# A change to a kernel

A Trainium2 kernel in Tile for eight cores. Each change is traced through the code before it is run; then its result is given, and at the end why.

## The inputs

From the reference program:

~~~python
D_MODEL = 2048
BATCH = 1
SEQ = 256
DEPTH = 1
GDN_HEADS = 8
GDN_HEAD_DIM = 128
GDN_WIDTH = GDN_HEADS * GDN_HEAD_DIM
CONV_WIDTH = 4
GDN_CHUNK = 64
MOBA_HEADS = 8
MOBA_HEAD_DIM = 128
MOBA_WIDTH = MOBA_HEADS * MOBA_HEAD_DIM
MOBA_BLOCK = 256
MOBA_TOPK = 3
MOBA_QCHUNK = 128
NORM_EPS = 1e-6
NEG_INF = -1e30
SPLITS = (3 * GDN_WIDTH, GDN_WIDTH, GDN_HEADS, GDN_HEADS, 3 * MOBA_WIDTH, MOBA_WIDTH, D_MODEL, D_MODEL)
IN_WIDTH = 3 * GDN_WIDTH + GDN_WIDTH + 2 * GDN_HEADS + 3 * MOBA_WIDTH + MOBA_WIDTH + 2 * D_MODEL
kernel_name = "hybrid_gdn_moba_gated_merge"
_drawn_inputs = setup_float32
def setup_float32(seed: int = 0) -> dict:
    key = jax.random.key(0)
    ks = jax.random.split(key, 12)
    f32 = jnp.float32
    x = jax.random.normal(ks[0], (BATCH, SEQ, D_MODEL), f32)
    pre_norm_w = 1.0 + 0.05 * jax.random.normal(ks[1], (DEPTH, D_MODEL), f32)
    w_in = jax.random.normal(ks[2], (DEPTH, D_MODEL, IN_WIDTH), f32) * (D_MODEL ** -0.5)
    conv_w = jax.random.normal(ks[3], (DEPTH, CONV_WIDTH, 3 * GDN_WIDTH), f32) * (CONV_WIDTH ** -0.5)
    a_log = jnp.log(jax.random.uniform(ks[4], (DEPTH, GDN_HEADS), f32, minval=1.0, maxval=16.0))
    dt = jnp.exp(jax.random.uniform(ks[5], (DEPTH, GDN_HEADS), f32, minval=np.log(1e-3), maxval=np.log(1e-1)))
    dt_bias = dt + jnp.log(-jnp.expm1(-dt))
    gdn_norm_w = 1.0 + 0.05 * jax.random.normal(ks[6], (DEPTH, GDN_HEAD_DIM), f32)
    w_branch_a = jax.random.normal(ks[7], (DEPTH, GDN_WIDTH, D_MODEL), f32) * (GDN_WIDTH ** -0.5)
    w_branch_b = jax.random.normal(ks[8], (DEPTH, MOBA_WIDTH, D_MODEL), f32) * (MOBA_WIDTH ** -0.5)
    w_out = jax.random.normal(ks[9], (DEPTH, D_MODEL, D_MODEL), f32) * (D_MODEL ** -0.5)
    post_norm_w = 1.0 + 0.05 * jax.random.normal(ks[10], (DEPTH, D_MODEL), f32)
    return {"x": x, "pre_norm_w": pre_norm_w, "w_in": w_in, "conv_w": conv_w, "a_log": a_log,
            "dt_bias": dt_bias, "gdn_norm_w": gdn_norm_w, "w_branch_a": w_branch_a,
            "w_branch_b": w_branch_b, "w_out": w_out, "post_norm_w": post_norm_w}
def setup_float32(seed=0):
    import zlib
    import numpy as np
    out = dict(_drawn_inputs(seed))
    spreads = {}
    factors = {}
    for name, (base, spread) in spreads.items():
        noise = np.random.default_rng([zlib.crc32(name.encode()), seed]).standard_normal(out[name].shape)
        drawn = base * np.exp(spread * noise) if base else spread * noise
        out[name] = __import__('jax').numpy.asarray(drawn.astype(out[name].dtype))
    for name, factor in factors.items():
        out[name] = (out[name] * factor).astype(out[name].dtype)
    return out
def setup_inputs():
    return {k: jnp.asarray(v).astype(jnp.bfloat16) for k, v in setup_float32(0).items()}
~~~

## The kernel

This version passes the check below.

~~~python
from concourse import mybir
import concourse.bass as bass
from concourse.libnrt import (
    TRN2_NUM_CORES_PER_NODE as NODE,
    PhysicalAddress,
    get_dma_mask_from_physical,
    logical_to_physical_core_id,
)
from concourse.kernels.custom_comms.operand import DstId, remote_transfer
ALU = mybir.AluOpType
ACTF = mybir.ActivationFunctionType
AX = mybir.AxisListType
BF = mybir.dt.bfloat16
F32 = mybir.dt.float32
F16 = mybir.dt.float16
SYNC = mybir.DependencyInfo(mybir.DependencyClass.Sync, mybir.DependencyReason.DATA)
NEG = -1e30
EPS = 1e-6
MESH = ("core_a", "core_b", "hbm")
def input_shard_spec():
    return {
        "w_branch_a": (None, None, MESH),
        "w_branch_b": (None, None, MESH),
        "w_out": (None, None, MESH),
        "post_norm_w": (None, MESH),
        "a_log": (None, MESH),
        "dt_bias": (None, MESH),
    }
def pair_plan(node_id_4):
    phys = [logical_to_physical_core_id(lg, node_id_4, trn_type="TRN2") for lg in range(NODE)]
    out = {}
    for lg, ps in enumerate(phys):
        taken, writes = 0, []
        for pd in phys[lg - lg % 2:lg - lg % 2 + 2]:
            free = get_dma_mask_from_physical(ps, pd) & ~taken
            mine = [e for e in range(16) if free >> e & 1][:8]
            assert len(mine) == 8
            m = sum(1 << e for e in mine)
            taken |= m
            writes.append((pd, m))
        out[ps] = (lg % 2, writes)
    return out
def root_plan(node_id_4):
    phys = [logical_to_physical_core_id(lg, node_id_4, trn_type="TRN2") for lg in range(NODE)]
    out = {}
    for lg, ps in enumerate(phys):
        pd = phys[lg - lg % 8]
        free = get_dma_mask_from_physical(ps, pd)
        mine = [e for e in range(16) if free >> e & 1][:8]
        assert len(mine) == 8
        out[ps] = (lg % 8, pd, sum(1 << e for e in mine))
    return out
def kernel(tc, ins, outs):
    nc = tc.nc
    x = ins["x"][0]
    w_in = ins["w_in"][0].rearrange("(k p) c -> p k c", p=128)
    groups = [list(range(8))]
    pairs = [pair_plan(i) for i in range(2)]
    roots = [root_plan(i) for i in range(2)]
    n_arms = NODE if pairs[0] == pairs[1] and roots[0] == roots[1] else 4 * NODE
    with tc.sbuf_pool(name="sb", bufs=1) as sb, tc.psum_pool(name="ps", bufs=1) as ps, tc.manual_schedule():
        mixer(tc, nc, ins, outs, x, w_in, groups, pairs, roots, n_arms, sb, ps)
def mixer(tc, nc, ins, outs, x, w_in, groups, pairs, roots, n_arms, sb, ps):
    def T(shape, dt, name, **kw):
        return sb.tile(shape, dt, name=name, **kw)
    BUFS = {"tr": 1, "pj": 3, "g": 4}
    def P(shape, tag, name, dt=F32):
        return ps.tile(shape, dt, name=name, tag=tag, bufs=BUFS[tag])
    flying = []
    def load(out, in_, depth=3, eng=nc.sync):
        d = eng.dma_start(out=out, in_=in_)
        if len(flying) >= depth:
            e = flying[-depth]
            tc.add_manual_dep(d.ins, e.ins.name, SYNC, reason="DMA turn")
        flying.append(d)
        return d
    nc.scalar.preload_act_table_set("natural_log_exp_and_others")
    prow = T([16, 128], BF, "prow")
    nc.scalar.dma_start(out=prow[:], in_=ins["pre_norm_w"][0].rearrange("(k p) -> k p", p=128))
    xt = T([128, 2, 2048], BF, "xt")
    xr = x.rearrange("(t p) d -> p t d", p=128)
    def load_x(c, eng):
        load(xt[:, :, c * 512:(c + 1) * 512], xr[:, :, c * 512:(c + 1) * 512], 8, eng)
    load_x(0, nc.sync)
    load_x(1, nc.scalar)
    load_x(2, nc.sync)
    load_x(3, nc.scalar)
    pid = nc.sync.partition_id()
    par = pid % 2
    pc0 = (pid // 2) * 256
    W = {}
    def load_w(name, col, parts, depth=3):
        if name not in W:
            W[name] = T([128, 16, 256], BF, name)
        for q in parts:
            load(W[name][:, 4 * q:4 * q + 4, :], w_in[:, 4 * q:4 * q + 4, bass.ds(col, 256)], depth)
    load_w("w1", pc0 + 1024 + par * 1024, range(4), 8)
    wba = T([128, 16, 16], BF, "wba")
    load(wba[:], w_in[:, :, 4096:4112], 8)
    sc2 = T([1, 2], BF, "sc2")
    nc.sync.dma_start(out=sc2[:, 0:1], in_=ins["a_log"][:, :])
    nc.sync.dma_start(out=sc2[:, 1:2], in_=ins["dt_bias"][:, :])
    load_w("w2", pc0 + par * 3072, range(4), 5)
    load_w("w3", pc0 + 4112 + par * 1024, range(4))
    load_w("w4", pc0 + 4112 + 2048 + par * 1024, range(4))
    load_w("wga", pid * 256 + 8208, range(4))
    wa = T([128, 8, 256], BF, "wa")
    war = ins["w_branch_a"][0].rearrange("(h p) c -> p h c", p=128)
    wb = T([128, 8, 256], BF, "wb")
    wbr = ins["w_branch_b"][0].rearrange("(h p) c -> p h c", p=128)
    load_w("wgb", pid * 256 + 8208 + 2048, range(4))
    for h in range(2):
        load(wa[:, 4 * h:4 * h + 4, :], war[:, 4 * h:4 * h + 4, :])
    for h in range(2):
        load(wb[:, 4 * h:4 * h + 4, :], wbr[:, 4 * h:4 * h + 4, :])
    wo = T([128, 16, 256], BF, "wo")
    wor = ins["w_out"][0].rearrange("(h p) c -> p h c", p=128)
    for h in range(4):
        load(wo[:, h * 4:(h + 1) * 4, :], wor[:, h * 4:(h + 1) * 4, :])
    pnw = T([128, 256], BF, "pnw")
    load(pnw[:], ins["post_norm_w"][:, :].to_broadcast([128, 256]))
    ones_b = T([128, 128], BF, "ones_b")
    nc.gpsimd.memset(ones_b[:], 1.0)
    identb = T([128, 128], BF, "identb")
    nc.gpsimd.affine_select(out=identb[:], in_=ones_b[:], pattern=[[-1, 128]], compare_op=ALU.is_equal,
                            fill=0.0, base=0, channel_multiplier=1)
    ones_f = T([128, 128], F32, "ones_f")
    nc.vector.memset(ones_f[:], 1.0)
    zb = T([128, 128], BF, "zb")
    nc.vector.memset(zb[:], 0.0)
    half_p = T([128, 2], F32, "half_p")
    nc.vector.memset(half_p[:], 0.5)
    half_n = T([128, 2], F32, "half_n")
    nc.vector.memset(half_n[:], -0.5)
    eps2 = T([128, 2], F32, "eps2")
    nc.vector.memset(eps2[:], EPS)
    rows = T([16, 128], BF, "rows")
    nc.vector.memset(rows[:], 0.0)
    rec = [T([128, 2, 260], BF, f"rec{i}") for i in range(4)]
    nc.vector.memset(rec[0][:, :, 0:4], 0.0)
    nc.vector.memset(rec[1][:, :, 0:4], 0.0)
    ev_a = T([128, 8, 256], BF, "ev_a")
    ev_b = T([128, 8, 256], BF, "ev_b")
    ev_m = T([128, 8, 256], BF, "ev_m")
    ev_n = [T([128, 8, 128], BF, f"ev_n{t}") for t in range(2)]
    ev_y = [T([128, 17, 65], F32, f"ev_y{c}") for c in range(2)]
    for e in ev_y:
        nc.vector.memset(e[:, 0:16, :], 0.0)
        nc.vector.memset(e[:, 16:17, :], 4 * EPS)
    pid_v = nc.vector.partition_id()
    warm = P([128, 128], "g", "warm")
    for i in range(19):
        nc.tensor.matmul(warm[:], lhsT=identb[:], rhs=identb[:], start=(i == 0), stop=(i == 18))
    pid_p = nc.gpsimd.partition_id()
    for s in (1, 2, 0):
        nc.gpsimd.dma_start(out=rows[4 * s:4 * s + 4, :],
                            in_=ins["conv_w"][0][:, bass.ds(pid_p * 128 + s * 1024, 128)])
    nc.gpsimd.dma_start(out=rows[12:13, :], in_=ins["gdn_norm_w"][:, :])
    cc_cm = tc.collective(replica_groups=groups, sems=13,
                          shared_outs=[r[:] for r in (*rec, ev_a, ev_b, ev_m, *ev_n, *ev_y)])
    cc = cc_cm.__enter__()
    tri_b = T([128, 128], BF, "tri_b")
    nc.gpsimd.affine_select(out=tri_b[:], in_=ones_b[:], pattern=[[1, 128]], compare_op=ALU.is_ge,
                            fill=0.0, base=0, channel_multiplier=-1)
    m_incl = T([128, 128], BF, "m_incl")
    nc.gpsimd.affine_select(out=m_incl[:], in_=zb[:], pattern=[[-1, 128]], compare_op=ALU.is_ge,
                            fill=NEG, base=0, channel_multiplier=1)
    tri_s = T([128, 128], F32, "tri_s")
    nc.gpsimd.affine_select(out=tri_s[:], in_=ones_f[:], pattern=[[1, 128]], compare_op=ALU.is_gt,
                            fill=0.0, base=0, channel_multiplier=-1)
    bd = T([128, 128], BF, "bd")
    bv = bd[:].rearrange("p (n b) -> p n b", b=16)
    nc.gpsimd.affine_select(out=bv, in_=ones_b[:].rearrange("p (n b) -> p n b", b=16), pattern=[[-16, 8], [0, 16]],
                            compare_op=ALU.is_ge, fill=0.0, base=0, channel_multiplier=1)
    nc.gpsimd.affine_select(out=bv, in_=bv, pattern=[[16, 8], [0, 16]],
                            compare_op=ALU.is_ge, fill=0.0, base=15, channel_multiplier=-1)
    bdc = T([128, 128], BF, "bdc")
    nc.gpsimd.tensor_tensor(bdc[:], ones_b[:], bd[:], ALU.subtract)
    identh = T([128, 128], F16, "identh")
    nc.gpsimd.tensor_copy(identh[:], identb[:])
    pcol = T([128, 16], F32, "pcol")
    ssx = T([128, 3, 2], F32, "ssx")
    junk = T([128, 1024], BF, "junk")
    hT = T([128, 16, 256], BF, "hT")
    def turn(c):
        pt = P([128, 4, 256], "g", f"pt{c}", BF)
        for k in range(4):
            for t in range(2):
                nc.tensor.transpose(pt[:, k, t * 128:(t + 1) * 128],
                                    xt[:, t, (4 * c + k) * 128:(4 * c + k + 1) * 128], identb[:])
        if c == 0:
            ps_r = P([128, 16], "pj", "ps_r", BF)
            nc.tensor.transpose(ps_r[:], prow[:], identb[0:16, 0:16])
            nc.vector.tensor_copy(pcol[:], ps_r[:])
        nc.vector.tensor_tensor(hT[:, 4 * c:4 * c + 4, :], pt[:],
                                pcol[:, 4 * c:4 * c + 4].unsqueeze(2).to_broadcast([128, 4, 256]), ALU.mult)
        if c != 2:
            c0 = min(c, 2)
            for t in range(2):
                nc.scalar.activation(junk[:, 0:(c + 1 - c0) * 512], xt[:, t, c0 * 512:(c + 1) * 512], ACTF.Square,
                                     scale=2048 ** -0.5, accum_out=ssx[:, c0, t:t + 1])
    first = {}
    def sec0(q):
        for j in range(2):
            if j not in first:
                first[j] = P([128, 256], "pj", f"pp0{j}")
            for k in range(4 * q, 4 * q + 4):
                nc.tensor.matmul(first[j][:], lhsT=W["w1"][:, k, j * 128:(j + 1) * 128], rhs=hT[:, k, :],
                                 start=(k == 0), stop=(k == 15))
    turn(0)
    turn(1)
    turn(2)
    turn(3)
    ms = T([128, 2], F32, "ms")
    ms0 = T([128, 2], F32, "ms0")
    nc.gpsimd.tensor_tensor(ms0[:], ssx[:, 0, :], eps2[:], ALU.add)
    ms1 = T([128, 2], F32, "ms1")
    nc.gpsimd.tensor_tensor(ms1[:], ssx[:, 1, :], ms0[:], ALU.add)
    rstd = T([128, 2], F32, "rstd")
    lnm = T([128, 2], F32, "lnm")
    for t in range(2):
        nc.scalar.activation(lnm[:, t:t + 1], ssx[:, 2, t:t + 1], ACTF.Ln, bias=ms1[:, t:t + 1])
    rhl = T([128, 2, 2], BF, "rhl")
    nc.scalar.activation(rhl[:, 0, :], lnm[:], ACTF.Exp, scale=-0.5)
    nc.scalar.activation(rstd[:], lnm[:], ACTF.Exp, scale=-0.5)
    nc.gpsimd.tensor_tensor(rhl[:, 1, :], rstd[:], rhl[:, 0, :], ALU.subtract)
    sec0(0)
    sec0(1)
    sec0(2)
    ps_rb = P([128, 256], "g", "ps_rb")
    for t in range(2):
        for i in range(2):
            nc.tensor.matmul(ps_rb[:, t * 128:(t + 1) * 128], lhsT=rhl[:, i, t:t + 1].to_broadcast([128, 128]),
                             rhs=identb[:], start=(i == 0), stop=(i == 1))
    rbc = T([128, 256], F32, "rbc")
    nc.scalar.copy(rbc[:], ps_rb[:])
    ps_c = P([128, 16], "g", "ps_c", BF)
    nc.tensor.transpose(ps_c[:], rows[:], identb[0:16, 0:16])
    ccol = T([128, 16], F32, "ccol")
    nc.vector.tensor_copy(ccol[:], ps_c[:])
    hw = T([128, 1], F32, "hw")
    nc.vector.tensor_scalar(hw[:], ccol[:, 12:13], 0.5, None, op0=ALU.mult)
    sc2f = T([1, 2], F32, "sc2f")
    nc.vector.tensor_copy(sc2f[:], sc2[:])
    diag = []
    for j in range(4):
        d = T([128, 128], BF, f"dg{j}")
        nc.vector.tensor_scalar(d[:], identb[:], ccol[:, 4 + j:5 + j], None, op0=ALU.mult)
        diag.append(d)
    sec0(3)
    ps_s = P([128, 2], "g", "ps_s")
    nc.tensor.matmul(ps_s[:], lhsT=ones_f[0:1, :], rhs=sc2f[:], start=True, stop=True)
    negA = T([128, 1], F32, "negA")
    nc.scalar.activation(negA[:], ps_s[:, 0:1], ACTF.Exp)
    sec = [T([128, 2, 256], BF, f"sec{i}") for i in range(4)]
    def swap(i):
        for arm in tc.SwitchCoreId([mybir.EngineType.Pool], n=n_arms):
            me, writes = pairs[arm.node_id_4 & 1][arm.pa.phys]
            tr = []
            for j, (dst, mask) in enumerate(writes):
                pa = PhysicalAddress.from_phys(dst)
                tr.append(remote_transfer(dst_ids=[DstId(rid=pa.rid, pnc=pa.pnc)], dma_engine_mask=mask,
                                          remote_sem=cc.sems[i].sem, src=sec[i][:, j, :],
                                          dst=rec[i][:, me, 4:260]))
            cc.remote_dma_fused(tr)
        cc.wait_inc(cc.sems[i], 16, acquire=[rec[i][:]])
    def gather(i, dst, src):
        inc = cc.remote_dma_broadcast_einops(dst[:], src[:], remote_sem=cc.sems[i], repeat="R p f -> S p R f")
        cc.wait_inc(cc.sems[i], inc, acquire=[dst[:]])
    for j in range(2):
        nc.vector.tensor_tensor(sec[0][:, j, :], first[j][:], rbc[:], ALU.mult)
    swap(0)
    tga = T([128, 2, 256], F32, "tga")
    tgb = T([128, 2, 256], F32, "tgb")
    def stream():
        pq = [P([128, 256], "pj", f"pp1{j}") for j in range(2)]
        for k in range(16):
            for j in range(2):
                nc.tensor.matmul(pq[j][:], lhsT=W["w2"][:, k, j * 128:(j + 1) * 128], rhs=hT[:, k, :],
                                 start=(k == 0), stop=(k == 15))
                if k == 15:
                    def out(j=j):
                        nc.vector.tensor_tensor(sec[1][:, j, :], pq[j][:], rbc[:], ALU.mult)
                        if j == 1:
                            swap(1)
                    held.append(out)
                yield
        for i, w in ((2, "w3"), (3, "w4")):
            for j in range(2):
                p = P([128, 256], "pj", f"pp{i}{j}")
                for k in range(16):
                    nc.tensor.matmul(p[:], lhsT=W[w][:, k, j * 128:(j + 1) * 128], rhs=hT[:, k, :],
                                     start=(k == 0), stop=(k == 15))
                    if k == 15:
                        nc.vector.tensor_tensor(sec[i][:, j, :], p[:], rbc[:], ALU.mult)
                        if j == 1:
                            swap(i)
                    yield
        for c in range(2):
            p = P([128, 256], "pj", f"pga{c}")
            for k in range(16):
                nc.tensor.matmul(p[:], lhsT=W["wga"][:, k, c * 128:(c + 1) * 128], rhs=hT[:, k, :],
                                 start=(k == 0), stop=(k == 15))
                if k == 15:
                    g = T([128, 256], F32, f"gga{c}")
                    nc.vector.tensor_tensor(g[:], p[:], rbc[:], ALU.mult)
                    nc.scalar.activation(tga[:, c, :], g[:], ACTF.Tanh, scale=0.5)
                yield
        for t, c in ((0, 0), (0, 1), (1, 0), (1, 1)):
            sl = slice(t * 128, (t + 1) * 128)
            if (t, c) != (0, 1):
                p = P([128, 2, 128], "pj", f"pgb{t}{c}")
            for k in range(16):
                nc.tensor.matmul(p[:, c, :], lhsT=W["wgb"][:, k, c * 128:(c + 1) * 128], rhs=hT[:, k, sl],
                                 start=(k == 0), stop=(k == 15))
                if k == 15 and (t, c) != (0, 0):
                    cs = slice(0, 2) if t == 0 else slice(c, c + 1)
                    n = cs.stop - cs.start
                    g = T([128, n, 128], F32, f"ggb{t}{c}")
                    nc.vector.tensor_tensor(g[:], p[:, cs, :], rbc[:, sl].unsqueeze(1).to_broadcast([128, n, 128]),
                                            ALU.mult)
                    nc.scalar.activation(tgb[:, cs, sl], g[:], ACTF.Tanh, scale=0.5)
                yield
    held = []
    left = stream()
    count = [0]
    def fill(n):
        for _ in range(n):
            if next(left, 0) != 0:
                count[0] += 1
    def flush():
        while held:
            held.pop(0)()
    def fill_to(n):
        fill(n - count[0])
    ps_ba = P([128, 2, 16], "g", "ps_ba")
    for t in range(2):
        for k in range(16):
            nc.tensor.matmul(ps_ba[:, t, :], lhsT=hT[:, k, t * 128:(t + 1) * 128], rhs=wba[:, k, :],
                             start=(k == 0), stop=(k == 15))
    dtb = T([128, 1], F32, "dtb")
    nc.vector.tensor_copy(dtb[:], ps_s[:, 1:2])
    ba = T([128, 2, 16], F32, "ba")
    for t in range(2):
        nc.vector.tensor_scalar(ba[:, t, :], ps_ba[:, t, :], rstd[:, t:t + 1], None, op0=ALU.mult)
    zg = T([128, 2], F32, "zg")
    nc.vector.tensor_scalar(zg[:], ba[:, :, bass.ds(pid_v + 8, 1)], dtb[:], None, op0=ALU.add)
    zabs = T([128, 2], F32, "zabs")
    nc.vector.scalar_tensor_tensor(zabs[:], zg[:], -1.0, zg[:], op0=ALU.mult, op1=ALU.min)
    zexp = T([128, 2], F32, "zexp")
    nc.scalar.activation(zexp[:], zabs[:], ACTF.Exp)
    zln = T([128, 2], F32, "zln")
    nc.scalar.activation(zln[:], zexp[:], ACTF.Ln, bias=1.0)
    bcol = T([128, 2], F32, "bcol")
    nc.vector.tensor_copy(bcol[:], ba[:, :, bass.ds(pid_v, 1)])
    zsp = T([128, 2], F32, "zsp")
    nc.vector.scalar_tensor_tensor(zsp[:], zg[:], 0.0, zln[:], op0=ALU.max, op1=ALU.add)
    gcol = T([128, 2], F32, "gcol")
    nc.vector.tensor_scalar(gcol[:], zsp[:], negA[:], -1.0, op0=ALU.mult, op1=ALU.mult)
    ghl = T([128, 2, 2], BF, "ghl")
    nc.vector.tensor_copy(ghl[:, 0, :], gcol[:])
    nc.vector.tensor_tensor(ghl[:, 1, :], gcol[:], ghl[:, 0, :], ALU.subtract)
    tb = T([128, 2], F32, "tb")
    nc.scalar.activation(tb[:], bcol[:], ACTF.Tanh, scale=0.5)
    beta = T([128, 2], F32, "beta")
    nc.vector.tensor_scalar(beta[:], tb[:], 0.5, 0.5, op0=ALU.mult, op1=ALU.add)
    def conv_pool(xp, s, name):
        r = None
        for j in range(4):
            m = T([128, 256], F32, f"cm{j}_{name}")
            nc.gpsimd.tensor_scalar(m[:], xp[:, 1 + j:257 + j], ccol[:, 4 * s + j:4 * s + j + 1], 1.0,
                                    op0=ALU.mult, op1=ALU.mult)
            if r is not None:
                a = T([128, 256], F32, f"ca{j}_{name}")
                nc.gpsimd.tensor_tensor(a[:], r[:], m[:], ALU.add)
                m = a
            r = m
        return r
    def silu2(pc, name):
        th = T([128, 256], F32, f"th_{name}")
        nc.scalar.activation(th[:], pc[:], ACTF.Tanh, scale=0.5)
        o = T([128, 256], BF, f"cs_{name}")
        nc.vector.scalar_tensor_tensor(o[:], th[:], 1.0, pc[:], op0=ALU.add, op1=ALU.mult)
        return o
    fill(14)
    pcv = conv_pool(rec[0][:, 1, :], 2, "v")
    pck = P([128, 256], "g", "pck")
    for j in range(4):
        nc.tensor.matmul(pck[:], lhsT=diag[j][:], rhs=rec[0][:, 0, 1 + j:257 + j], start=(j == 0), stop=(j == 3))
    fill(4)
    kT = silu2(pck, "k")
    sqk = T([128, 256], BF, "sqk")
    nc.scalar.activation(sqk[:], kT[:], ACTF.Square)
    ps_gc = P([128, 2], "g", "ps_gc")
    for i in range(2):
        nc.tensor.matmul(ps_gc[:], lhsT=tri_b[:], rhs=ghl[:, i, :], start=(i == 0), stop=(i == 1))
    gc = T([128, 2], F32, "gc")
    nc.vector.tensor_copy(gc[:], ps_gc[:])
    pd = P([128, 2, 128], "g", "pd")
    for t in range(2):
        for i in range(2):
            nc.tensor.matmul(pd[:, t, :], lhsT=ghl[:, i, t:t + 1].to_broadcast([128, 128]), rhs=tri_b[:],
                             start=(i == 0), stop=(i == 1))
    dm = T([128, 2, 128], F32, "dm")
    for t in range(2):
        nc.vector.tensor_scalar(dm[:, t, :], pd[:, t, :], gc[:, t:t + 1], 0.0, op0=ALU.subtract, op1=ALU.min)
    de = T([128, 2, 128], F32, "de")
    nc.scalar.activation(de[:], dm[:], ACTF.Exp)
    eg1 = T([128, 1], F32, "eg1")
    nc.scalar.activation(eg1[:], gc[:, 1:2], ACTF.Exp)
    egb = T([128, 128], F32, "egb")
    nc.scalar.activation(egb[:], pd[:, 1, :], ACTF.Exp)
    fill(4)
    ps_sk = P([128, 2], "g", "ps_sk")
    for t in range(2):
        nc.tensor.matmul(ps_sk[:, t:t + 1], lhsT=sqk[:, t * 128:(t + 1) * 128], rhs=ones_b[:, 0:1],
                         start=True, stop=True)
    ssk = T([128, 2], F32, "ssk")
    nc.vector.tensor_scalar(ssk[:], ps_sk[:], 4 * EPS, None, op0=ALU.add)
    rk2 = T([128, 2], F32, "rk2")
    nc.vector.reciprocal(rk2[:], ssk[:])
    cc_ = T([128, 2], F32, "cc_")
    nc.vector.tensor_tensor(cc_[:], rk2[:], beta[:], ALU.mult)
    dd = T([128, 2, 2, 128], F32, "dd")
    nc.vector.tensor_tensor(dd[:, :, 0, :], de[:], tri_s[:].unsqueeze(1).to_broadcast([128, 2, 128]), ALU.mult)
    nk = T([128, 2], F32, "nk")
    nc.gpsimd.tensor_tensor(nk[:], ssk[:], half_p[:], ALU.pow)
    LT = T([128, 2, 128], F16, "LT")
    pg = [P([128, 128], "g", f"pg{t}") for t in range(2)]
    for t in range(2):
        nc.tensor.matmul(pg[t][:], lhsT=kT[:, t * 128:(t + 1) * 128], rhs=kT[:, t * 128:(t + 1) * 128],
                         start=True, stop=True)
        nc.vector.scalar_tensor_tensor(LT[:, t, :], pg[t][:], cc_[:, t:t + 1], dd[:, t, 0, :],
                                       op0=ALU.mult, op1=ALU.mult)
    nc.gpsimd.tensor_tensor(dd[:, :, 1, :], de[:], tri_b[:].unsqueeze(1).to_broadcast([128, 2, 128]), ALU.mult)
    fill(12)
    def bc2(m):
        return m[:].unsqueeze(1).to_broadcast([128, 2, 128])
    pl = P([128, 2, 128], "tr", "pl", F16)
    for t in range(2):
        nc.tensor.transpose(pl[:, t, :], LT[:, t, :], identh[:])
    p1T = T([128, 2, 128], F16, "p1T")
    nc.vector.tensor_tensor(p1T[:], LT[:], bc2(bd), ALU.mult)
    p1 = T([128, 2, 128], F16, "p1")
    nc.vector.tensor_tensor(p1[:], pl[:], bc2(bd), ALU.mult)
    flush()
    tt0 = T([128, 2, 128], F16, "tt0")
    nN = T([128, 2, 128], F16, "nN")
    fill(8)
    cur = [(p1[:, t, :], p1T[:, t, :]) for t in range(2)]
    tt = [tt0[:, t, :] for t in range(2)]
    rhs = [T([128, 128], BF, "rhs0"), T([128, 256], BF, "rhs1")]
    kd0 = T([128, 128], BF, "kd0")
    nkh = T([128, 2], F32, "nkh")
    def power(step):
        nxt = list(cur)
        if step < 3:
            n = 2 if step < 2 else 1
            for t in range(2):
                a, aT = cur[t]
                pp = P([128, 2, 128], "g", f"pw{step}{t}")
                nc.tensor.matmul(pp[:, 0, :], lhsT=aT, rhs=a, start=True, stop=True)
                if n == 2:
                    nc.tensor.matmul(pp[:, 1, :], lhsT=a, rhs=aT, start=True, stop=True)
                o = T([128, 2, 128], F16, f"po{step}{t}")
                nc.scalar.copy(o[:, 0:n, :], pp[:, 0:n, :])
                nxt[t] = (o[:, 0, :], o[:, 1, :])
        if step > 0:
            for t in range(2):
                pp = P([128, 128], "g", f"tw{step}{t}")
                nc.tensor.matmul(pp[:], lhsT=cur[t][0], rhs=tt[t], start=True, stop=True)
                o = T([128, 128], F16, f"to{step}{t}")
                nc.vector.tensor_tensor(o[:], pp[:], tt[t], ALU.add)
                tt[t] = o[:]
        cur[:] = nxt
    power(0)
    nc.vector.tensor_tensor(tt0[:], bc2(identh), p1T[:], ALU.subtract)
    nc.vector.tensor_tensor(nN[:], pl[:], bc2(bdc), ALU.mult)
    pcq = conv_pool(rec[1][:, 0, :], 0, "q")
    fill(5)
    power(1)
    vT = silu2(pcv, "v")
    nc.vector.tensor_scalar(nkh[:], nk[:], 0.5, None, op0=ALU.mult)
    kcd = T([128, 1], F32, "kcd")
    nc.vector.tensor_tensor(kcd[:], de[:, 0, 127:128], cc_[:, 0:1], ALU.mult)
    pk = P([128, 2, 128], "tr", "pk", BF)
    for t in range(2):
        nc.tensor.transpose(pk[:, t, :], kT[:, t * 128:(t + 1) * 128], identb[:])
    nc.scalar.activation(kd0[:], pk[:, 0, :], ACTF.Copy, scale=kcd[:])
    nc.scalar.activation(rhs[1][:, 128:256], pk[:, 1, :], ACTF.Copy, scale=eg1[:])
    fill(6)
    power(2)
    fill(4)
    pv = P([128, 2, 128], "g", "pv", BF)
    for t in range(2):
        nc.tensor.transpose(pv[:, t, :], vT[:, t * 128:(t + 1) * 128], identb[:])
    for t in range(2):
        nc.scalar.activation(rhs[t][:, 0:128], pv[:, t, :], ACTF.Copy, scale=nkh[:, t:t + 1])
    fill(4)
    power(3)
    fill(7)
    xs, ys = [], []
    for t in range(2):
        px = P([128, 2, 128], "g", f"px{t}")
        nc.tensor.matmul(px[:, 0, :], lhsT=tt[t], rhs=nN[:, t, :], start=True, stop=True)
        nc.tensor.matmul(px[:, 1, :], lhsT=nN[:, t, :], rhs=tt[t], start=True, stop=True)
        xn = T([128, 2, 128], F16, f"xn{t}")
        nc.scalar.activation(xn[:], px[:], ACTF.Copy, scale=-1.0)
        xs.append(xn)
    for t in range(2):
        n = 128 * (t + 1)
        py0 = P([128, n], "g", f"py0{t}")
        nc.tensor.matmul(py0[:], lhsT=tt[t], rhs=rhs[t][:], start=True, stop=True)
        y0 = T([128, n], BF, f"y0{t}")
        nc.scalar.copy(y0[:], py0[:])
        ys.append(y0)
    def apply(name, t, mT, y):
        n = 128 * (t + 1)
        p = P([128, n], "g", f"pa_{name}{t}")
        nc.tensor.matmul(p[:], lhsT=mT, rhs=y[:], start=True, stop=True)
        o = T([128, n], BF, f"{name}{t}")
        nc.vector.tensor_tensor(o[:], p[:], y[:], ALU.add)
        return o
    qT = silu2(pcq, "q")
    fill(4)
    x2 = []
    for t in range(2):
        xn = xs[t]
        p2 = P([128, 2, 128], "g", f"p2{t}")
        nc.tensor.matmul(p2[:, 0, :], lhsT=xn[:, 1, :], rhs=xn[:, 0, :], start=True, stop=True)
        nc.tensor.matmul(p2[:, 1, :], lhsT=xn[:, 0, :], rhs=xn[:, 1, :], start=True, stop=True)
        o = T([128, 2, 128], F16, f"x2{t}")
        nc.scalar.copy(o[:], p2[:])
        x2.append(o)
    ys = [apply("y1", t, xs[t][:, 1, :], ys[t]) for t in range(2)]
    sqq = T([128, 256], BF, "sqq")
    nc.scalar.activation(sqq[:], qT[:], ACTF.Square)
    fill(6)
    x4 = []
    for t in range(2):
        p4 = P([128, 128], "g", f"p4{t}")
        nc.tensor.matmul(p4[:], lhsT=x2[t][:, 0, :], rhs=x2[t][:, 1, :], start=True, stop=True)
        o = T([128, 128], F16, f"x4{t}")
        nc.scalar.copy(o[:], p4[:])
        x4.append(o)
    fill(3)
    ys = [apply("y2", t, x2[t][:, 1, :], ys[t]) for t in range(2)]
    qg1 = T([128, 128], F32, "qg1")
    nc.gpsimd.tensor_tensor(qg1[:], qT[:, 128:256], egb[:], ALU.mult)
    zc = rec[1][:, 1, 4:260]
    tz = T([128, 256], F32, "tz")
    nc.scalar.activation(tz[:], zc, ACTF.Tanh, scale=0.5)
    zw = T([128, 256], F32, "zw")
    nc.scalar.activation(zw[:], zc, ACTF.Copy, scale=hw[:])
    gzb = T([128, 256], BF, "gzb")
    nc.vector.scalar_tensor_tensor(gzb[:], tz[:], 1.0, zw[:], op0=ALU.add, op1=ALU.mult)
    ps_sq = P([128, 2], "tr", "ps_sq")
    for t in range(2):
        nc.tensor.matmul(ps_sq[:, t:t + 1], lhsT=sqq[:, t * 128:(t + 1) * 128], rhs=ones_b[:, 0:1],
                         start=True, stop=True)
    eq = T([128, 2], F32, "eq")
    nc.vector.tensor_scalar(eq[:], ps_sq[:], 4 * EPS, EPS * 128, op0=ALU.add, op1=ALU.mult)
    fill(6)
    us = []
    for t in range(2):
        n = 128 * (t + 1)
        p = P([128, n], "g", f"pa_u{t}")
        nc.tensor.matmul(p[:], lhsT=x4[t][:], rhs=ys[t][:], start=True, stop=True)
        o = T([128, n], BF, f"uu{t}")
        nc.vector.tensor_tensor(o[:], p[:], ys[t][:], ALU.add)
        us.append(o)
    u0, uw1 = us
    AT = T([128, 2, 128], BF, "AT")
    for t in range(2):
        pa = P([128, 128], "g", f"pa{t}")
        nc.tensor.matmul(pa[:], lhsT=kT[:, t * 128:(t + 1) * 128], rhs=qT[:, t * 128:(t + 1) * 128],
                         start=True, stop=True)
        nc.vector.scalar_tensor_tensor(AT[:, t, :], pa[:], cc_[:, t:t + 1], dd[:, t, 1, :],
                                       op0=ALU.mult, op1=ALU.mult)
    fill(8)
    pS = P([128, 128], "g", "pS")
    nc.tensor.matmul(pS[:], lhsT=kd0[:], rhs=u0[:], start=True, stop=True)
    S1 = T([128, 128], BF, "S1")
    nc.scalar.copy(S1[:], pS[:])
    ss_o = T([128, 2], F32, "ss_o")
    po = [P([128, 128], "g", f"po_{t}") for t in range(2)]
    nc.tensor.matmul(po[0][:], lhsT=AT[:, 0, :], rhs=u0[:], start=True, stop=True)
    nc.scalar.activation(junk[:, 0:128], po[0][:], ACTF.Square, accum_out=ss_o[:, 0:1])
    pgz = P([128, 2, 128], "tr", "pgz", BF)
    for t in range(2):
        nc.tensor.transpose(pgz[:, t, :], gzb[:, t * 128:(t + 1) * 128], identb[:])
    gzt = T([128, 2, 128], BF, "gzt")
    nc.scalar.copy(gzt[:], pgz[:])
    fill(2)
    pm = P([128, 128], "g", "pm")
    nc.tensor.matmul(pm[:], lhsT=uw1[:, 128:256], rhs=AT[:, 1, :], start=True, stop=True)
    pT1 = T([128, 128], BF, "pT1")
    nc.vector.tensor_tensor(pT1[:], qg1[:], pm[:], ALU.subtract)
    fill(7)
    nc.tensor.matmul(po[1][:], lhsT=AT[:, 1, :], rhs=uw1[:, 0:128], start=True, stop=False)
    nc.tensor.matmul(po[1][:], lhsT=pT1[:], rhs=S1[:], start=False, stop=True)
    nc.scalar.activation(junk[:, 0:128], po[1][:], ACTF.Square, accum_out=ss_o[:, 1:2])
    mo_ = T([128, 2], F32, "mo_")
    nc.vector.scalar_tensor_tensor(mo_[:], ss_o[:], 1.0 / 128, eq[:], op0=ALU.mult, op1=ALU.add)
    ro = T([128, 2], F32, "ro")
    nc.gpsimd.tensor_tensor(ro[:], mo_[:], half_n[:], ALU.pow)
    mq = rec[2][:, 0, 4:260]
    mk = rec[2][:, 1, 4:260]
    scale = 128 ** -0.5
    pqs = []
    for t in range(2):
        n = 128 * (t + 1)
        pq = P([128, n], "g", f"pq{t}")
        for c in range(t + 1):
            nc.tensor.matmul(pq[:, c * 128:(c + 1) * 128], lhsT=mq[:, t * 128:(t + 1) * 128],
                             rhs=mk[:, c * 128:(c + 1) * 128], start=True, stop=(c < t))
        nc.tensor.matmul(pq[:, t * 128:n], lhsT=identb[:], rhs=m_incl[:], start=False, stop=True)
        pqs.append(pq)
    pr = []
    for t in range(2):
        n = 128 * (t + 1)
        pq = pqs[t]
        mx = T([128, 1], F32, f"mx{t}")
        nc.vector.reduce_max(mx[:], pq[:], axis=AX.X)
        nmx = T([128, 1], F32, f"nmx{t}")
        nc.vector.tensor_scalar(nmx[:], mx[:], -scale, None, op0=ALU.mult)
        pe = T([128, n], F32, f"pe{t}")
        sm = T([128, 1], F32, f"sm{t}")
        nc.scalar.activation(pe[:], pq[:], ACTF.Exp, bias=nmx[:], scale=scale, accum_out=sm[:])
        pr.append((pe, sm))
    fill(14)
    oa = T([128, 2, 128], BF, "oa")
    for t in range(2):
        nc.vector.scalar_tensor_tensor(oa[:, t, :], po[t][:], ro[:, t:t + 1], gzt[:, t, :],
                                       op0=ALU.mult, op1=ALU.mult)
    pbs = []
    for t in range(2):
        pe, sm = pr[t]
        rs = T([128, 1], F32, f"rs{t}")
        nc.vector.reciprocal(rs[:], sm[:])
        pb = T([128, 128 * (t + 1)], BF, f"pb{t}")
        nc.vector.tensor_scalar(pb[:], pe[:], rs[:], None, op0=ALU.mult)
        pbs.append(pb)
    mz = rec[3][:, 1, 4:260]
    tmz = T([128, 256], F32, "tmz")
    nc.scalar.activation(tmz[:], mz, ACTF.Tanh, scale=0.5)
    tmz2 = T([128, 256], F32, "tmz2")
    nc.vector.tensor_scalar(tmz2[:], tmz[:], 0.5, 0.5, op0=ALU.mult, op1=ALU.add)
    sz = T([128, 256], F32, "sz")
    nc.gpsimd.tensor_tensor(sz[:], tmz2[:], mz, ALU.mult)
    pmv = P([128, 2, 128], "g", "pmv", BF)
    for t in range(2):
        nc.tensor.transpose(pmv[:, t, :], rec[3][:, 0, 4 + t * 128:132 + t * 128], identb[:])
    poT = P([128, 256], "tr", "poT", BF)
    for t in range(2):
        nc.tensor.transpose(poT[:, t * 128:(t + 1) * 128], oa[:, t, :], identb[:])
    oaT = T([128, 256], BF, "oaT")
    nc.scalar.copy(oaT[:], poT[:])
    gather(5, ev_a, oaT)
    mv = T([128, 2, 128], BF, "mv")
    nc.scalar.copy(mv[:], pmv[:])
    fill(6)
    ppt = P([128, 3, 128], "tr", "ppt", BF)
    nc.tensor.transpose(ppt[:, 0, :], pbs[0][:], identb[:])
    nc.tensor.transpose(ppt[:, 1, :], pbs[1][:, 0:128], identb[:])
    nc.tensor.transpose(ppt[:, 2, :], pbs[1][:, 128:256], identb[:])
    pts = T([128, 3, 128], BF, "pts")
    nc.scalar.copy(pts[:], ppt[:])
    fill(4)
    fill(9)
    pob = P([128, 256], "g", "pob")
    nc.tensor.matmul(pob[:, 0:128], lhsT=mv[:, 0, :], rhs=pts[:, 0, :], start=True, stop=True)
    nc.tensor.matmul(pob[:, 128:256], lhsT=mv[:, 0, :], rhs=pts[:, 1, :], start=True, stop=False)
    nc.tensor.matmul(pob[:, 128:256], lhsT=mv[:, 1, :], rhs=pts[:, 2, :], start=False, stop=True)
    obT = T([128, 256], BF, "obT")
    nc.vector.tensor_tensor(obT[:], pob[:], sz[:], ALU.mult)
    gather(4, ev_b, obT)
    fill_to(160)
    fa = T([128, 2, 256], F32, "fa")
    for c in range(2):
        pa_ = P([128, 256], "g", f"pua{c}")
        for h in range(8):
            nc.tensor.matmul(pa_[:], lhsT=wa[:, h, c * 128:(c + 1) * 128], rhs=ev_a[:, h, :],
                             start=(h == 0), stop=(h == 7))
        nc.vector.scalar_tensor_tensor(fa[:, c, :], tga[:, c, :], 1.0, pa_[:], op0=ALU.add, op1=ALU.mult)
    def merge(slot, dst, t, cs):
        sl = slice(t * 128, (t + 1) * 128)
        n = cs.stop - cs.start
        pb_ = P([128, n, 128], "g", f"pub{slot}")
        for c in range(n):
            for h in range(8):
                nc.tensor.matmul(pb_[:, c, :], lhsT=wb[:, h, (cs.start + c) * 128:(cs.start + c + 1) * 128],
                                 rhs=ev_b[:, h, sl], start=(h == 0), stop=(h == 7))
        f = T([128, n, 128], F32, f"fb{slot}")
        nc.vector.scalar_tensor_tensor(f[:], tgb[:, cs, sl], 1.0, pb_[:], op0=ALU.add, op1=ALU.mult)
        mT = T([128, n * 128], BF, f"mT{slot}")
        nc.vector.tensor_tensor(mT[:].rearrange("p (c i) -> p c i", c=n), fa[:, cs, sl], f[:], ALU.add)
        gather(slot, dst, mT)
    merge(6, ev_m, 0, slice(0, 2))
    fill_to(176)
    merge(7, ev_n[0], 1, slice(0, 1))
    fill_to(192)
    merge(10, ev_n[1], 1, slice(1, 2))
    nc.scalar.preload_act_table_set("sqrt_and_others")
    yb = [T([128, 2, 65], F32, f"yb{t}") for t in range(2)]
    def out_mm(p, t, c, cols):
        for r in range(8):
            m = ev_m[:, r, c * 128:(c + 1) * 128] if t == 0 else ev_n[c][:, r, :]
            nc.tensor.matmul(p[:], lhsT=m, rhs=wo[:, 2 * r + c, cols],
                             start=(c == 0 and r == 0), stop=(c == 1 and r == 7))
    def out_part(p, t, h):
        nc.scalar.activation(junk[:, h * 128:(h + 1) * 128], p[:], ACTF.Square, scale=2048 ** -0.5,
                             accum_out=yb[t][:, h, 64:65])
        nc.vector.tensor_tensor(yb[t][:, h, 0:64].bitcast(BF), p[:], pnw[:, h * 128:(h + 1) * 128], ALU.mult)
    for t in range(2):
        for h in range(2):
            p = P([128, 128], "g", f"py{t}{h}")
            for c in range(2):
                out_mm(p, t, c, slice(h * 128, (h + 1) * 128))
            out_part(p, t, h)
    for arm in tc.SwitchCoreId([mybir.EngineType.Pool], n=n_arms):
        me, dst, mask = roots[arm.node_id_4 & 1][arm.pa.phys]
        pa = PhysicalAddress.from_phys(dst)
        for t in range(2):
            for h in range(2):
                sem = cc.sems[(8, 9, 11, 12)[2 * t + h]]
                cc.remote_dma_fused([remote_transfer(
                    dst_ids=[DstId(rid=pa.rid, pnc=pa.pnc)], dma_engine_mask=mask, remote_sem=sem.sem,
                    src=yb[t][:, h:h + 1, :], dst=ev_y[t][:, 2 * me + h:2 * me + h + 1, :])])
                if me == 0:
                    cc.wait_inc(sem, 64, acquire=[ev_y[t][:]])
    out_r = outs[0][0].rearrange("(t p) d -> p t d", p=128)
    pf = {}
    for t in range(2):
        for c in (2, 3):
            pf[t, c] = P([128, 512], "pj" if (t, c) == (1, 3) else "g" if c == 2 or t == 1 else "tr", f"pf{t}{c}")
            nc.tensor.matmul(pf[t, c][:], lhsT=identb[:], rhs=xt[:, t, c * 512:(c + 1) * 512],
                             start=True, stop=False)
    ry = [T([128, 1], F32, f"ry{t}") for t in range(2)]
    dgy = [T([128, 128], BF, f"dgy{t}") for t in range(2)]
    ot = [T([128, 2048], BF, f"ot{t}") for t in range(2)]
    def sum_y(t):
        sy = T([128, 1], F32, f"sy{t}")
        nc.vector.tensor_reduce(sy[:], ev_y[t][:, :, 64:65].rearrange("p a b -> p (a b)"),
                                axis=AX.X, op=ALU.add)
        return sy
    def root_y(t, sy):
        qy = T([128, 1], F32, f"qy{t}")
        nc.scalar.activation(qy[:], sy[:], ACTF.Sqrt)
        nc.vector.reciprocal(ry[t][:], qy[:])
        nc.vector.tensor_scalar(dgy[t][:], identb[:], ry[t][:], None, op0=ALU.mult)
    def four(ap):
        return ap.rearrange("p (a b) -> p a b", a=4)
    def y_of(t, c):
        return ev_y[t][:, 4 * c:4 * c + 4, 0:64].bitcast(BF)
    def by_dve(t, c):
        nc.vector.scalar_tensor_tensor(four(ot[t][:, c * 512:(c + 1) * 512]), y_of(t, c), ry[t][:],
                                       four(xt[:, t, c * 512:(c + 1) * 512]), op0=ALU.mult, op1=ALU.add)
    def by_pool(t, c):
        tmp = T([128, 512], F32, f"tmp{t}{c}")
        nc.gpsimd.tensor_scalar(four(tmp[:]), y_of(t, c), ry[t][:], 1.0, op0=ALU.mult, op1=ALU.mult)
        nc.gpsimd.tensor_tensor(ot[t][:, c * 512:(c + 1) * 512], tmp[:], xt[:, t, c * 512:(c + 1) * 512], ALU.add)
    def pe_part(t, c):
        nc.tensor.matmul(four(pf[t, c][:]), lhsT=dgy[t][:], rhs=y_of(t, c), start=False, stop=True)
    def act_part(t, c):
        nc.scalar.copy(ot[t][:, c * 512:(c + 1) * 512], pf[t, c][:])
    def store(t, c, n=1, eng=nc.sync):
        eng.dma_start(out=out_r[:, t, c * 512:(c + n) * 512], in_=ot[t][:, c * 512:(c + n) * 512])
    sy0 = sum_y(0)
    root_y(0, sy0)
    pe_part(0, 2)
    pe_part(0, 3)
    by_dve(0, 0)
    by_pool(0, 1)
    act_part(0, 2)
    sy1 = sum_y(1)
    root_y(1, sy1)
    act_part(0, 3)
    store(0, 0)
    store(0, 2, 2)
    pe_part(1, 2)
    pe_part(1, 3)
    by_dve(1, 0)
    act_part(1, 2)
    store(0, 1)
    store(1, 0)
    store(1, 2)
    by_dve(1, 1)
    act_part(1, 3)
    store(1, 1)
    store(1, 3, 1, nc.scalar)
    cc_cm.__exit__(None, None, None)
~~~

## The check

Each version is built for the chip and then run in the instruction-level simulator with its race detector on. The run must end, and the outputs must be finite and agree with the reference within bounds. A version can fail by a data race, a semaphore race, a deadlock, NaN or inf, wrong values, a read of memory that it has not written, or a refusal by the build. The simulator fills memory that was never written with NaN and refuses most reads of bytes that still belong to an earlier tile. Tile gives a tile its slot at its first write; tiles of one tag take their slots in the order in which the code first writes them, while other ready work may be reordered; a deadlock over slots is found when the kernel is built.

## Change 1, to the kernel above

~~~diff
--- before.py
+++ after.py
@@ -227,21 +227,19 @@
     sec0(0)
     sec0(1)
     sec0(2)
-    ps_rb = P([128, 256], "g", "ps_rb")
-    for t in range(2):
-        for i in range(2):
-            nc.tensor.matmul(ps_rb[:, t * 128:(t + 1) * 128], lhsT=rhl[:, i, t:t + 1].to_broadcast([128, 128]),
-                             rhs=identb[:], start=(i == 0), stop=(i == 1))
-    rbc = T([128, 256], F32, "rbc")
-    nc.scalar.copy(rbc[:], ps_rb[:])
     ps_c = P([128, 16], "g", "ps_c", BF)
     nc.tensor.transpose(ps_c[:], rows[:], identb[0:16, 0:16])
     ccol = T([128, 16], F32, "ccol")
     nc.vector.tensor_copy(ccol[:], ps_c[:])
     hw = T([128, 1], F32, "hw")
     nc.vector.tensor_scalar(hw[:], ccol[:, 12:13], 0.5, None, op0=ALU.mult)
-    sc2f = T([1, 2], F32, "sc2f")
-    nc.vector.tensor_copy(sc2f[:], sc2[:])
+    ps_rb = P([128, 256], "g", "ps_rb")
+    for t in range(2):
+        for i in range(2):
+            nc.tensor.matmul(ps_rb[:, t * 128:(t + 1) * 128], lhsT=rhl[:, i, t:t + 1].to_broadcast([128, 128]),
+                             rhs=identb[:], start=(i == 0), stop=(i == 1))
+    rbc = T([128, 256], F32, "rbc")
+    nc.scalar.copy(rbc[:], ps_rb[:])
     diag = []
     for j in range(4):
         d = T([128, 128], BF, f"dg{j}")
@@ -249,7 +247,7 @@
         diag.append(d)
     sec0(3)
     ps_s = P([128, 2], "g", "ps_s")
-    nc.tensor.matmul(ps_s[:], lhsT=ones_f[0:1, :], rhs=sc2f[:], start=True, stop=True)
+    nc.tensor.matmul(ps_s[:], lhsT=ones_b[0:1, :], rhs=sc2[:], start=True, stop=True)
     negA = T([128, 1], F32, "negA")
     nc.scalar.activation(negA[:], ps_s[:, 0:1], ACTF.Exp)
     sec = [T([128, 2, 256], BF, f"sec{i}") for i in range(4)]
@@ -345,25 +343,22 @@
         nc.vector.tensor_scalar(ba[:, t, :], ps_ba[:, t, :], rstd[:, t:t + 1], None, op0=ALU.mult)
     zg = T([128, 2], F32, "zg")
     nc.vector.tensor_scalar(zg[:], ba[:, :, bass.ds(pid_v + 8, 1)], dtb[:], None, op0=ALU.add)
-    zabs = T([128, 2], F32, "zabs")
-    nc.vector.scalar_tensor_tensor(zabs[:], zg[:], -1.0, zg[:], op0=ALU.mult, op1=ALU.min)
-    zexp = T([128, 2], F32, "zexp")
-    nc.scalar.activation(zexp[:], zabs[:], ACTF.Exp)
-    zln = T([128, 2], F32, "zln")
+    zz = T([128, 4], F32, "zz")
+    nc.vector.scalar_tensor_tensor(zz[:, 0:2], zg[:], -1.0, zg[:], op0=ALU.mult, op1=ALU.min)
+    nc.vector.tensor_scalar(zz[:, 2:4], ba[:, :, bass.ds(pid_v, 1)].rearrange("p a b -> p (a b)"), -1.0, None,
+                            op0=ALU.mult)
+    zexp = T([128, 4], F32, "zexp")
+    nc.scalar.activation(zexp[:], zz[:], ACTF.Exp)
+    zln = T([128, 4], F32, "zln")
     nc.scalar.activation(zln[:], zexp[:], ACTF.Ln, bias=1.0)
-    bcol = T([128, 2], F32, "bcol")
-    nc.vector.tensor_copy(bcol[:], ba[:, :, bass.ds(pid_v, 1)])
     zsp = T([128, 2], F32, "zsp")
-    nc.vector.scalar_tensor_tensor(zsp[:], zg[:], 0.0, zln[:], op0=ALU.max, op1=ALU.add)
+    nc.vector.scalar_tensor_tensor(zsp[:], zg[:], 0.0, zln[:, 0:2], op0=ALU.max, op1=ALU.add)
     gcol = T([128, 2], F32, "gcol")
     nc.vector.tensor_scalar(gcol[:], zsp[:], negA[:], -1.0, op0=ALU.mult, op1=ALU.mult)
     ghl = T([128, 2, 2], BF, "ghl")
     nc.vector.tensor_copy(ghl[:, 0, :], gcol[:])
     nc.vector.tensor_tensor(ghl[:, 1, :], gcol[:], ghl[:, 0, :], ALU.subtract)
-    tb = T([128, 2], F32, "tb")
-    nc.scalar.activation(tb[:], bcol[:], ACTF.Tanh, scale=0.5)
     beta = T([128, 2], F32, "beta")
-    nc.vector.tensor_scalar(beta[:], tb[:], 0.5, 0.5, op0=ALU.mult, op1=ALU.add)
     def conv_pool(xp, s, name):
         r = None
         for j in range(4):
@@ -382,15 +377,23 @@
         o = T([128, 256], BF, f"cs_{name}")
         nc.vector.scalar_tensor_tensor(o[:], th[:], 1.0, pc[:], op0=ALU.add, op1=ALU.mult)
         return o
-    fill(14)
     pcv = conv_pool(rec[0][:, 1, :], 2, "v")
+    fill(5)
     pck = P([128, 256], "g", "pck")
     for j in range(4):
         nc.tensor.matmul(pck[:], lhsT=diag[j][:], rhs=rec[0][:, 0, 1 + j:257 + j], start=(j == 0), stop=(j == 3))
-    fill(4)
-    kT = silu2(pck, "k")
+    ek = T([128, 256], F32, "ek")
+    nc.scalar.activation(ek[:], pck[:], ACTF.Exp, scale=-1.0)
+    lk = T([128, 256], F32, "lk")
+    nc.scalar.activation(lk[:], ek[:], ACTF.Ln, bias=1.0)
+    sk = T([128, 256], F32, "sk")
+    nc.scalar.activation(sk[:], lk[:], ACTF.Exp, scale=-1.0)
+    nc.scalar.activation(beta[:], zln[:, 2:4], ACTF.Exp, scale=-1.0)
+    kT = T([128, 256], BF, "kT")
+    nc.vector.tensor_tensor(kT[:], sk[:], pck[:], ALU.mult)
     sqk = T([128, 256], BF, "sqk")
     nc.scalar.activation(sqk[:], kT[:], ACTF.Square)
+    fill(9)
     ps_gc = P([128, 2], "g", "ps_gc")
     for i in range(2):
         nc.tensor.matmul(ps_gc[:], lhsT=tri_b[:], rhs=ghl[:, i, :], start=(i == 0), stop=(i == 1))
@@ -410,13 +413,14 @@
     nc.scalar.activation(eg1[:], gc[:, 1:2], ACTF.Exp)
     egb = T([128, 128], F32, "egb")
     nc.scalar.activation(egb[:], pd[:, 1, :], ACTF.Exp)
-    fill(4)
+    nc.scalar.preload_act_table_set("exp_and_others")
+    fill(5)
     ps_sk = P([128, 2], "g", "ps_sk")
     for t in range(2):
         nc.tensor.matmul(ps_sk[:, t:t + 1], lhsT=sqk[:, t * 128:(t + 1) * 128], rhs=ones_b[:, 0:1],
                          start=True, stop=True)
     ssk = T([128, 2], F32, "ssk")
-    nc.vector.tensor_scalar(ssk[:], ps_sk[:], 4 * EPS, None, op0=ALU.add)
+    nc.vector.tensor_scalar(ssk[:], ps_sk[:], EPS, None, op0=ALU.add)
     rk2 = T([128, 2], F32, "rk2")
     nc.vector.reciprocal(rk2[:], ssk[:])
     cc_ = T([128, 2], F32, "cc_")
@@ -433,7 +437,7 @@
         nc.vector.scalar_tensor_tensor(LT[:, t, :], pg[t][:], cc_[:, t:t + 1], dd[:, t, 0, :],
                                        op0=ALU.mult, op1=ALU.mult)
     nc.gpsimd.tensor_tensor(dd[:, :, 1, :], de[:], tri_b[:].unsqueeze(1).to_broadcast([128, 2, 128]), ALU.mult)
-    fill(12)
+    fill(8)
     def bc2(m):
         return m[:].unsqueeze(1).to_broadcast([128, 2, 128])
     pl = P([128, 2, 128], "tr", "pl", F16)
@@ -477,9 +481,12 @@
     nc.vector.tensor_tensor(tt0[:], bc2(identh), p1T[:], ALU.subtract)
     nc.vector.tensor_tensor(nN[:], pl[:], bc2(bdc), ALU.mult)
     pcq = conv_pool(rec[1][:, 0, :], 0, "q")
+    th_v = T([128, 256], F32, "th_v")
+    nc.scalar.activation(th_v[:], pcv[:], ACTF.Tanh, scale=0.5)
     fill(5)
     power(1)
-    vT = silu2(pcv, "v")
+    vT = T([128, 256], BF, "vT")
+    nc.vector.scalar_tensor_tensor(vT[:], th_v[:], 1.0, pcv[:], op0=ALU.add, op1=ALU.mult)
     nc.vector.tensor_scalar(nkh[:], nk[:], 0.5, None, op0=ALU.mult)
     kcd = T([128, 1], F32, "kcd")
     nc.vector.tensor_tensor(kcd[:], de[:, 0, 127:128], cc_[:, 0:1], ALU.mult)
@@ -489,14 +496,13 @@
     nc.scalar.activation(kd0[:], pk[:, 0, :], ACTF.Copy, scale=kcd[:])
     nc.scalar.activation(rhs[1][:, 128:256], pk[:, 1, :], ACTF.Copy, scale=eg1[:])
     fill(6)
+    pv = P([128, 2, 128], "tr", "pv", BF)
+    for t in range(2):
+        nc.tensor.transpose(pv[:, t, :], vT[:, t * 128:(t + 1) * 128], identb[:])
     power(2)
-    fill(4)
-    pv = P([128, 2, 128], "g", "pv", BF)
-    for t in range(2):
-        nc.tensor.transpose(pv[:, t, :], vT[:, t * 128:(t + 1) * 128], identb[:])
     for t in range(2):
         nc.scalar.activation(rhs[t][:, 0:128], pv[:, t, :], ACTF.Copy, scale=nkh[:, t:t + 1])
-    fill(4)
+    fill(6)
     power(3)
     fill(7)
     xs, ys = [], []
@@ -677,12 +683,14 @@
     gather(4, ev_b, obT)
     fill_to(160)
     fa = T([128, 2, 256], F32, "fa")
-    for c in range(2):
-        pa_ = P([128, 256], "g", f"pua{c}")
-        for h in range(8):
-            nc.tensor.matmul(pa_[:], lhsT=wa[:, h, c * 128:(c + 1) * 128], rhs=ev_a[:, h, :],
-                             start=(h == 0), stop=(h == 7))
-        nc.vector.scalar_tensor_tensor(fa[:, c, :], tga[:, c, :], 1.0, pa_[:], op0=ALU.add, op1=ALU.mult)
+    def branch_a(t):
+        sl = slice(t * 128, (t + 1) * 128)
+        pa_ = P([128, 2, 128], "g", f"pua{t}")
+        for c in range(2):
+            for h in range(8):
+                nc.tensor.matmul(pa_[:, c, :], lhsT=wa[:, h, c * 128:(c + 1) * 128], rhs=ev_a[:, h, sl],
+                                 start=(h == 0), stop=(h == 7))
+        nc.vector.scalar_tensor_tensor(fa[:, :, sl], tga[:, :, sl], 1.0, pa_[:], op0=ALU.add, op1=ALU.mult)
     def merge(slot, dst, t, cs):
         sl = slice(t * 128, (t + 1) * 128)
         n = cs.stop - cs.start
@@ -696,7 +704,9 @@
         mT = T([128, n * 128], BF, f"mT{slot}")
         nc.vector.tensor_tensor(mT[:].rearrange("p (c i) -> p c i", c=n), fa[:, cs, sl], f[:], ALU.add)
         gather(slot, dst, mT)
+    branch_a(0)
     merge(6, ev_m, 0, slice(0, 2))
+    branch_a(1)
     fill_to(176)
     merge(7, ev_n[0], 1, slice(0, 1))
     fill_to(192)
@@ -748,7 +758,7 @@
         qy = T([128, 1], F32, f"qy{t}")
         nc.scalar.activation(qy[:], sy[:], ACTF.Sqrt)
         nc.vector.reciprocal(ry[t][:], qy[:])
-        nc.vector.tensor_scalar(dgy[t][:], identb[:], ry[t][:], None, op0=ALU.mult)
+        nc.scalar.activation(dgy[t][:], identb[:], ACTF.Copy, scale=ry[t][:])
     def four(ap):
         return ap.rearrange("p (a b) -> p a b", a=4)
     def y_of(t, c):
@@ -771,13 +781,14 @@
     pe_part(0, 2)
     pe_part(0, 3)
     by_dve(0, 0)
+    store(0, 0)
     by_pool(0, 1)
     act_part(0, 2)
+    store(0, 2)
     sy1 = sum_y(1)
     root_y(1, sy1)
     act_part(0, 3)
-    store(0, 0)
-    store(0, 2, 2)
+    store(0, 3)
     pe_part(1, 2)
     pe_part(1, 3)
     by_dve(1, 0)
~~~

### Trace

1. The diff, hunk by hunk.
   - `ps_c`/`ccol`/`hw` move ahead of `ps_rb`/`rbc` (tag "g"), and `sc2f` goes.
   - `ps_s` now multiplies `ones_b[0:1, :]` by `sc2`, both bf16.
   - `zabs`, `bcol` and `tb` become a four-column `zz`/`zexp`/`zln`; `beta` is written later.
   - `fill(14)` goes and `fill(5)` comes after `pcv`; `fill(4)` before `kT` goes. `kT` is built from `ek`, `lk`, `sk`; `fill(9)` follows `sqk`.
   - A table preload is added, `fill(4)` becomes `fill(5)`, and `ssk` adds `EPS`.
   - `fill(12)` becomes `fill(8)`.
   - `th_v` and `vT` are split, `pv` moves to tag "tr", and fills change around `power(2)`.
   - Branch A is split by `t` into `branch_a`.
   - `dgy` goes to ScalarE, and the stores are regrouped.

2. `ps_rb` and `ps_c`. Both are one-bank "g" tiles with 4 slots. `ps_c` is read by the `ccol` copy, and `ps_rb` by `nc.scalar.copy(rbc[:], ps_rb[:])`. Neither tile's reader depends on the other's later slot. The first use of `rbc` is in `sec[0]`, below both. Closed.

3. `ps_s`. `sc2` is filled by the two DMAs from `a_log` and `dt_bias`, and `ones_b` by the GpSimd memset. The operands are 1 partition by 128 and 1 by 2, and multiplying by 1.0 into fp32 PSUM gives the same values as the fp32 copy did. `sc2f` has no other reader.

4. The gate columns. `zz[:, 0:2]` is -|zg| and `zz[:, 2:4]` is -b, so all four columns are written before `zexp`. `zln[:, 2:4]` is ln(1+exp(-b)), and `beta` = exp(-zln) is sigmoid(b). It is written after `lk`/`sk` and before its first reader, `cc_`. The names `tb` and `bcol` have no remaining reader. The values agree.

5. The k scale. `kT` = `sk`·`pck` is silu, where the old tile held twice silu. `ssk` moves from `4 * EPS` to `EPS`, which matches. In `LT` and `kd0`, the factor `cc_` = beta/ssk and the `nk` = sqrt(ssk) in the right-hand side make the k scale cancel. `qT` keeps the doubled form, with `eq` still adding `4 * EPS`. Exp and Ln share the set preloaded at the start; the Trainium skill says that set holds both. The later preload of `exp_and_others` precedes the Tanh calls, and that set includes tanh. Closed.

6. The fills. `stream` carries work that must happen at fixed places. For `w2` it runs `for k in range(16)` and `for j in range(2)`, yielding once per matmul, hence 32 yields. At k == 15 it does not evacuate directly:
   `held.append(out)`
   The j = 0 closure is appended during call 31, and the j = 1 closure, which also calls `swap(1)`, during call 32. Only `flush()` runs them:
   `while held: held.pop(0)()`
   `fill` itself runs nothing from `held`. Question: has the stream reached call 32 when `flush()` is traced after `p1`?
   - Before: 14 + 4 + 4 + 12 = 34 calls, so both closures are in `held`.
   - After: `fill(5)`, `fill(9)`, `fill(5)`, `fill(8)` give 27 calls. Call 1 is k=0, j=0; call 14 is k=6, j=1; call 27 is k=13, j=0. Nothing with k=15 has been reached, so `held` is empty and `flush()` does nothing.

7. Is there any later flush? The code has the single call `flush()` after `p1`, and the diff adds none. The following `fill(8)` brings the count to 35: calls 31 and 32 append both closures, and calls 33 to 35 start `w3`. The remaining fills and `fill_to` only advance `left`. The closures stay in the list to the end of the program.

8. Consequences. `sec[1]` is never written, since its only writer is `nc.vector.tensor_tensor(sec[1][:, j, :], pq[j][:], rbc[:], ALU.mult)` inside the closure. `swap(1)` is never traced, so no core sends into `rec[1]`, and the wait on `cc.sems[1]` with `acquire=[rec[1][:]]` does not exist either. With neither send nor wait, nothing hangs on that semaphore. `swap(2)` and `swap(3)` are called directly with their own semaphores.

9. Who writes `rec[1]` then? Only `nc.vector.memset(rec[1][:, :, 0:4], 0.0)`, columns 0 to 3. The first reader is `pcq = conv_pool(rec[1][:, 0, :], 0, "q")`. Its j = 0 trip reads columns 1 to 256, j = 2 reads 3 to 258, and j = 3 reads 4 to 259. Columns 4 to 259 have no writer on any core. Later `zc = rec[1][:, 1, 4:260]` reads the other half, also unwritten. The simulator holds NaN there, and `pcq` feeds `qT`, `AT` and the outputs. This read occurs on every schedule.

10. PSUM slots of "pj" after the lost closures: could the build block first? `pp10` and `pp11` have matmul writes and no reader, so their last accessors are the 16th matmuls of each. `pp21` can take a slot after those writes, with no wait on an absent evacuation. No cycle follows.

11. `pv` on tag "tr" with one slot. The order is `pl`, `pk`, `pv`, `ps_sq`. The last read of `pl` is `nN`, before `pk`; `pk` is read by `kd0` and `rhs[1]`, before the `pv` transposes; `pv` is read by the `rhs` copies after `power(2)`, and `power` uses only "g". `vT` is written before the transposes. No circular wait.

12. `branch_a(0)` writes `fa[:, :, 0:128]` before `merge(6)` reads it, and `branch_a(1)` writes the other half before `merge(7)`. `fill_to(160)` covers the 128 matmuls of `w2` to `w4` plus 32 of `wga`, so `tga` is written. The `pua` tile of 2×128 fp32 is 1 KiB, within a bank.

13. The tail. `dgy` by ScalarE Copy with `scale=ry[t][:]` follows the reciprocal that writes it. `store(0, 2)` follows `act_part(0, 2)`, and `store(0, 3)` follows `act_part(0, 3)`. All are in order by their data.

14. Weighing: the one fault is the fill total of 27 before the only `flush()`, which drops the `sec[1]` evacuation and `swap(1)`. It is certain on every schedule and is met at the GpSimd `conv_pool` read of `rec[1]`. The expected failure is a read of never-written SBUF, with NaN as its symptom further on if the read itself is let through.

Verdict before the run: it reads memory that it has not written, or goes out of bounds (chance of passing: 3 in 100).

### Result

The version read memory that it had not written, or went out of bounds.

~~~text
concourse.bass_interp.WorkerFailure: Worker process crashed during simulation: 1 (exit code 1), 2 (exit code 1), 3 (exit code 1), 4 (exit code 1), 5 (exit code 1), 6 (exit code 1)
Worker 1 raised RuntimeError: Attempt to read data for sbuf tensor rec1_177 (id: 29) accessed memory that's partially uninitialized
(The other workers' errors are in this exception's `raised`, and on stderr.)
~~~

## Trying a fix

Steps 6 to 9 found this fault. The message's `rec1_177` (id 29) is `rec[1]`, met on Worker 1, whose error alone is printed in full. The repair must run `flush()` after call 32 but before `pcq`; after the next `fill(8)`, at call 35, it does both.

~~~diff
--- before.py
+++ after.py
@@ -448,8 +448,8 @@
     p1 = T([128, 2, 128], F16, "p1")
     nc.vector.tensor_tensor(p1[:], pl[:], bc2(bd), ALU.mult)
-    flush()
     tt0 = T([128, 2, 128], F16, "tt0")
     nN = T([128, 2, 128], F16, "nN")
     fill(8)
+    flush()
     cur = [(p1[:, t, :], p1T[:, t, :]) for t in range(2)]
     tt = [tt0[:, t, :] for t in range(2)]
~~~

At call 35 `held` has both closures, so `sec[1]` is written and `swap(1)` fills `rec[1]` before `pcq`. Calls 33 to 35 write only `pp20`, in the slot of `pp01`, already read; `pp21` starts at call 49, after the flush. `swap(2)` comes at call 64, ahead of `mq` at 95, and `swap(3)` at 96, ahead of `mz` at 109. The remaining risk is a hidden fault in the new k path or the tail. Chance of passing: 90 in 100.

The patched version passed the check.

The pass, in the simulator and not on a chip, confirms that `sec[1]` and `swap(1)` are back before `pcq`. It does not test any hunk of the change alone. The patch cures the fault. The three `pp20` matmuls of calls 33 to 35 are traced before the evacuation. No other place appends to `held`.

## Why change 1 failed

The rule comes from the code: a closure in `held` runs only if it was appended before the one `flush()`, because `fill` drives the generator and runs nothing from the list. A late flush is safe as long as it precedes the first reader of `rec[1]` and the first write of `pp21`. Before the change, 34 calls stood ahead of `flush()`, two more than the 32 needed. A chip would be harmed too: by the code no core sends the q and z columns, so the branch would compute on leftover SBUF bytes.

The trace in hindsight. The forecast was right. Step 6 decided it by running the fills against the yields, and step 7 by finding the single `flush()`. Step 9 named the buffer that the message names.

Step 12 is false in its count: `w2` to `w4` give 96 yields, not 128, and `wga` gives 32 more, so `fill_to(160)` also covers the first 32 of `wgb`, which write the t = 0 half of `tgb` that `merge(6)` reads. Its conclusion that `tga` is written stands.

The result settles that the build accepts the version and that no slot deadlock precedes the read, as step 10 expected. The patched version, which keeps the other hunks, supports steps 2 to 5, 11 and 13, and the conclusion of step 12, in the simulator.

To carry over. When a change moves or shrinks filler calls that drive a generator with deferred closures, recount the steps before the one place that runs them, and check that each closure, sends included, has been appended by then.
